# A change to a kernel

A Trainium2 kernel in Tile. Each change is traced through the code before it is run; then its result is given, and at the end why.

## The inputs

From the reference program:

~~~python
D_MODEL = 1024
BATCH = 1
SEQ = 256
DEPTH = 1
POOL_WINDOWS = (2, 4, 8, 16)
POOL_GROUPS = len(POOL_WINDOWS)
POOL_WIDTH = D_MODEL // 2
POOL_GROUP_DIM = POOL_WIDTH // POOL_GROUPS
ATTN_HEADS = 8
HEAD_DIM = 64
ATTN_WIDTH = ATTN_HEADS * HEAD_DIM
MOBA_BLOCK = 256
MOBA_TOPK = 3
MOBA_Q_CHUNK = 64
ROPE_THETA = 500000.0
ROT_DIM = HEAD_DIM // 4
N_BRANCHES = 2
IN_PROJ_WIDTH = POOL_WIDTH + 3 * ATTN_WIDTH + N_BRANCHES * D_MODEL
PEER_HEADS = 8
PEER_NKEYS = 128
PEER_EXPERTS = PEER_NKEYS * PEER_NKEYS
PEER_QDIM = 256
PEER_HALF = PEER_QDIM // 2
PEER_TOPK = 16
PEER_TOKEN_CHUNK = 128
EPS = 1e-6
NEG = -1e30
CHUNK = 64
N_HEADS_A = 8
N_HEADS_B = 8
D_A = N_HEADS_A * HEAD_DIM
D_B = N_HEADS_B * HEAD_DIM
D_MIX = D_A + D_B
N_LEFT_CHUNKS = 8
BAND_CHUNKS = N_LEFT_CHUNKS + 1
REL_CLIP = 128
Q_BLOCK = 128
D_FF = 2816
CONV_WIDTH = 3
LN_EPS = 1e-5
DEEPNORM_ALPHA = (2.0 * DEPTH) ** 0.25
DEEPNORM_BETA = (8.0 * DEPTH) ** -0.25
PROJ_COLS = 3 * D_A + N_HEADS_A + 3 * D_B
def setup_inputs(seed=0):
    out = dict(first_inputs(seed))
    for name, value in second_inputs(seed + 1).items():
        if name != "x":
            out[name + "_2"] = value
    return out
def setup_inputs(seed=0):
    import zlib
    import numpy as np
    out = dict(_drawn_inputs(seed))
    spreads = {}
    factors = {'b_ada': 4.549,
     'norm_mix_g': 8.0,
     'pool_scale': 3.049,
     'norm_ffn_g': 18.483,
     'norm_final_g': 2.731,
     'b_forget_2': 37.784,
     'rel_bias_2': 3.541,
     'ln1_b_2': 2.828,
     'conv_b_2': 6.493,
     'ln2_b_2': 2.839}
    for name, (base, spread) in spreads.items():
        noise = np.random.default_rng([zlib.crc32(name.encode()), seed]).standard_normal(out[name].shape)
        drawn = base * np.exp(spread * noise) if base else spread * noise
        out[name] = __import__('jax').numpy.asarray(drawn.astype(out[name].dtype))
    for name, factor in factors.items():
        out[name] = (out[name] * factor).astype(out[name].dtype)
    return out
~~~

## The kernel

This version passes the check below. Parts that the changes do not touch are left out, as marked.

~~~python
from contextlib import ExitStack
import concourse.bass as bass
import concourse.tile as tile
from concourse import mybir
from concourse._compat import with_exitstack
F32 = mybir.dt.float32
F32R = mybir.dt.float32r
I32 = mybir.dt.int32
U32 = mybir.dt.uint32
AF = mybir.ActivationFunctionType
OP = mybir.AluOpType
AX = mybir.AxisListType
T, D = 256, 1024
KC = D // 128
NKEY = 128
NH, K = 8, 16
BIG = 1e30
EPS = 1e-6
LN_EPS = 1e-5
ALPHA = 2.0 ** 0.25
D_FF = 2816
FC = D_FF // 128
class Weights:
    def __init__(self, nc, pool, blocks, raw_ahead, split_ahead):
        self.nc, self.pool, self.blocks = nc, pool, blocks
        self.raw_ahead, self.split_ahead = raw_ahead, split_ahead
        self.raw, self.parts, self.ring, self.n_raw, self.n_split = {}, {}, set(), 0, 0
        self.elsewhere = set()
        self.limit, self.queue = len(blocks), nc.sync
    def _tile(self, i, tag, dt, bufs):
        a, b = self.blocks[i][1]
        t = self.pool.tile([128, 1056], dt, tag=tag, name=tag, bufs=bufs)
        return t[:, :a * b].rearrange("p (a b) -> p a b", a=a)
    def _split(self, i):
        raw = self.raw[i]
        if not self.blocks[i][2]:
            self.parts[i] = raw
            return
        hi = self._tile(i, "hi", F32R, self.split_ahead)
        lo = self._tile(i, "lo", F32R, self.split_ahead)
        self.nc.scalar.copy(hi, raw)
        self.nc.vector.tensor_tensor(lo, raw, hi.bitcast(F32), op=OP.subtract)
        self.parts[i] = (hi, lo)
        self.ring.discard(i)
    def place(self, i, t):
        a, b = self.blocks[i][1]
        self.raw[i] = t[:, :a * b].rearrange("p (a b) -> p a b", a=a)
        self.queue.dma_start(self.raw[i], self.blocks[i][0])
    def prefetch(self, upto=None):
        upto = min(len(self.blocks) if upto is None else upto, self.limit)
        while self.n_raw < upto and (self.n_raw in self.elsewhere or len(self.ring) < self.raw_ahead):
            i = self.n_raw
            if i not in self.elsewhere:
                self.raw[i] = self._tile(i, "raw", F32, self.raw_ahead)
                self.queue.dma_start(self.raw[i], self.blocks[i][0])
                self.ring.add(i)
            self.n_raw += 1
    def ensure(self, first, upto):
        self.ring = {i for i in self.ring if i >= first}
        self.prefetch()
        while self.n_split < min(upto, self.n_raw):
            self._split(self.n_split)
            self.n_split += 1
            self.prefetch()
    def get(self, i, ahead=None):
        self.ensure(i, i + (ahead or self.split_ahead))
        return self.parts.pop(i)
class Steps:
    def __init__(self, *gens):
        self.gens = list(gens)
    def run(self, n=1):
        for _ in range(n):
            while self.gens:
                try:
                    next(self.gens[0])
                    break
                except StopIteration:
                    self.gens.pop(0)
    def drain(self):
        while self.gens:
            self.run()
@with_exitstack
def fused_blocks_kernel(ctx: ExitStack, tc: tile.TileContext, a, out: bass.AP):
    nc = tc.nc
    ctx.enter_context(tc.manual_schedule())
    const = ctx.enter_context(tc.tile_pool(name="const", bufs=1))
    big = ctx.enter_context(tc.tile_pool(name="big", bufs=1))
    wpool = ctx.enter_context(tc.tile_pool(name="wpool", bufs=1))
    ps = ctx.enter_context(tc.tile_pool(name="ps", bufs=1, space=bass.MemoryType.PSUM))
    def slot(tag, name, dt=F32):
        return big.tile([128, 2064 if tag in "CD" else 2048], dt, tag=tag, name=name)[:, 0:2048]
    def slot3(tag, name, a_, dt=F32):
        return slot(tag, name, dt).rearrange("p (a b) -> p a b", a=a_)
    mm_pool = []
    def open_mm():
        mm_es = ExitStack()
        mm_pool[:] = [mm_es, mm_es.enter_context(tc.tile_pool(name="mm", bufs=2, space=bass.MemoryType.PSUM))]
    def close_mm():
        mm_pool[0].close()
    def mm_tile():
        return mm_pool[1].tile([128, 512], F32, tag="mm", name="mm")
    def aux_tile(name="aux"):
        return ps.tile([128, 512], F32, tag="aux", name=name, bufs=2)
    def mm3(o, lh, ll, rh, rl, first, last):
        nc.tensor.matmul(o, lh, rh, start=first, stop=False)
        nc.tensor.matmul(o, lh, rl, start=False, stop=False)
        nc.tensor.matmul(o, ll, rh, start=False, stop=last)
    def keep_clock(o, x, n):
        for _ in range(n):
            nc.tensor.matmul(o, x[:, 0, 0:128], x[:, 0:2, :], start=True, stop=True)
    def split(hi, lo, src):
        nc.scalar.copy(hi, src)
        nc.vector.tensor_tensor(lo, src, hi.bitcast(F32), op=OP.subtract)
    blocks, W = [], {}
    def block(src, shape, do_split=True):
        blocks.append((src, shape, do_split))
        return len(blocks) - 1
    def cols(key, w, c0, n):
        src = w[:, c0:c0 + n].rearrange("(k p) f -> p k f", p=128)
        W[key] = [block(src[:, k:k + 4], (4, n)) for k in range(0, w.shape[0] // 128, 4)]
    def add_dot(n):
        W["dot", n] = block(a["w_ada_t"][n * 128:(n + 1) * 128].rearrange("p (o f) -> p o f", o=1), (1, 1024), False)
    def add_ada(g, kc, half):
        c0 = g * 2048 + half * 1024
        W["ada", g, kc, half] = block(a["w_ada"][0][kc * 128:(kc + 1) * 128, c0:c0 + 1024]
                                      .rearrange("p (o f) -> p o f", o=2), (2, 512), False)
    def in_block(j, g):
        src = a["w_in"][0][g * 512:(g + 1) * 512, j * 256:(j + 1) * 256].rearrange("(k p) f -> p k f", p=128)
        W.setdefault(("in", j), []).append(block(src, (4, 256)))
    FIRST, ADA_STEPS = (2, 3, 4, 5, 6, 7), (2, 2)
# ... lines 131 to 162 left out
            for kc in (2 * j - 2, 2 * j - 1):
                W["down", kc] = block(w_down[kc * 128:(kc + 1) * 128].rearrange("p (o f) -> p o f", o=1), (1, 1024))
    ws = Weights(nc, wpool, blocks, 7, 6)
    wq_blocks = [i for j in range(8) for i in W["wq", j]]
    WQ_SLOTS = {"G": 4, "K": 14, "J": 6, "I": 2}
    IN_SLOTS = {'A': [(0, 0), (0, 1)]}
    ws.elsewhere = {wq_blocks[first + n] for first in WQ_SLOTS.values() for n in range(2)}
    ws.elsewhere |= {W["in", j][g] for slot_blocks in IN_SLOTS.values() for j, g in slot_blocks}
    def place(tag):
        first = WQ_SLOTS[tag]
        t = slot3(tag, "wq" + tag, 2)
        for n in range(2):
            ws.place(wq_blocks[first + n], t[:, n])
    side, ada_side = [Steps()], [Steps()]
    def ends(outs, i, kc, n):
        return kc == 0 and i == 0, kc == n - 1 and i == len(outs) - 1
    def token_major(key, acts, outs, steps=(1, 1), shared=True, evac=None):
        n = len(W[key]) * 4
        for g, i in enumerate(W[key]):
            w = ws.get(i)
            for t, o in enumerate(outs):
                ts = slice(t * 128, (t + 1) * 128)
                for k in range(4):
                    kc = 4 * g + k
                    h, l = acts(kc)
                    mm3(o, h[:, ts], l[:, ts], w[0][:, k, :], w[1][:, k, :], *(ends(outs, t, kc, n) if shared else (kc == 0, kc == n - 1)))
            if evac and i == W[key][-1]:
                evac()
            ada_side[0].run(ADA_STEPS[g])
            side[0].run(steps[g])
    def feature_major(key, acts, outs, steps=(1, 1), evac=None):
        n = len(W[key]) * 4
        for g, i in enumerate(W[key]):
            w = ws.get(i)
            for f, o in enumerate(outs):
                fs = slice(f * 128, (f + 1) * 128)
                for k in range(4):
                    kc = 4 * g + k
                    h, l = acts(kc)
                    mm3(o, w[0][:, k, fs], w[1][:, k, fs], h, l, *ends(outs, f, kc, n))
            if evac and i == W[key][-1]:
                evac()
            ada_side[0].run(ADA_STEPS[g])
            side[0].run(steps[g])
    def parts(hi, lo):
        return lambda kc: (hi[:, kc, :], lo[:, kc, :])
    def halves(o):
        return [o[:, 0:256], o[:, 256:512]]
    def pair3(o):
        return o.rearrange("p (c t) -> p c t", c=2)
    c_col = const.tile([128, 2, KC], F32, name="c_col")
    nc.sync.dma_start(c_col[:, 0], a["c_t"])
    ada_buf = slot3("A", "ada_buf", 2)
    c_all, ada_out = ada_buf[:, 0], ada_buf[:, 1]
    nc.sync.dma_start(c_all, a["c"].to_broadcast([128, D]))
    xT = slot3("B", "xT", KC)
    nc.sync.dma_start(xT, a["x_t"])
    vcol = const.tile([128, 76], F32, name="vcol")
    nc.sync.dma_start(vcol, a["cols1"])
    ws.prefetch(6)
    ident = const.tile([128, 128], F32, name="ident")
    nc.scalar.dma_start(ident, a["ident"])
    es = ExitStack()
    tmp = es.enter_context(tc.tile_pool(name="tmp1", bufs=2))
    pp = es.enter_context(tc.tile_pool(name="pp1", bufs=1, space=bass.MemoryType.PSUM))
    open_mm()
    ones = const.tile([128, 128], F32, name="ones")
    nc.vector.memset(ones, 1.0)
    eps_t = const.tile([128, 2], F32, name="eps_t")
    nc.vector.memset(eps_t[:, 0:1], EPS)
    nc.vector.memset(eps_t[:, 1:2], LN_EPS)
    nc.scalar.activation(ada_out, c_all, AF.Sigmoid)
    nc.vector.tensor_tensor(c_all, c_all, ada_out, op=OP.mult)
    nc.scalar.activation(c_col[:, 1], c_col[:, 0], AF.Sigmoid)
    G_MIX, P_SCALE, G_FFN, G_FIN = 48, 56, 60, 68
    modc = const.tile([128, 48], F32, name="modc")
    def square_sums(o, sq, dcs):
        for dc in dcs:
            for t in range(2):
                nc.tensor.matmul(o[:, t:t + 1], sq[:, dc, t * 128:(t + 1) * 128], ones[:, 0:1],
                                 start=dc == 0 and t == 0, stop=dc == KC - 1 and t == 1)
    def rstd_rows(o, rstd):
        nc.scalar.activation(rstd, o[:, 0:2], AF.Sqrt, bias=eps_t[:, 0:1], scale=1.0 / D)
        nc.vector.reciprocal(rstd, rstd)
        rows = o[:, 128:384]
        for t in range(2):
            nc.tensor.matmul(rows[:, t * 128:(t + 1) * 128], rstd[:, t:t + 1].to_broadcast([128, 128]), ident,
                             start=t == 0, stop=t == 1)
        return rows
    TILES = (slice(0, 128), slice(128, 384))
    def softmax(tmp, negs):
        sums = []
        for neg in negs:
            st = tmp.tile([128, 4], F32, tag="mnsm", name="mnsm", bufs=4)
            mn, sm = st[:, 0:2], st[:, 2:4]
            for i, s in enumerate(TILES):
                nc.vector.tensor_reduce(mn[:, i:i + 1], neg[:, s], axis=AX.X, op=OP.min)
            for i, s in enumerate(TILES):
                nc.scalar.activation(neg[:, s], neg[:, s], AF.Exp, bias=mn[:, i:i + 1], scale=-1.0,
                                     accum_out=sm[:, i:i + 1])
            sums.append(sm)
        for eng, neg, sm in zip((nc.gpsimd, nc.vector), negs, sums):
            nc.vector.reciprocal(sm, sm)
            for i, s in enumerate(TILES):
                eng.tensor_scalar(neg[:, s], neg[:, s], sm[:, i:i + 1], None, op0=OP.mult)
    def attention(pp, tmp, qT, kT, v, finish_logits, y_hi, y_lo, pairs=range(4), y_bufs=1):
        p, pts = {}, {}
        def scores(c):
            sc = [pp.tile([128, 512], F32, tag="s", name="sc", bufs=2)[:, 0:384] for _ in range(2)]
            for o, ts, ks in ((TILES[0], slice(0, 128), slice(0, 128)), (TILES[1], slice(128, 256), slice(0, 256))):
                for b in range(2):
                    r = slice(64 * b, 64 * b + 64)
                    nc.tensor.matmul(sc[b][:, o], qT[r, c, ts], kT[r, c, ks], start=True, stop=True)
            p[c] = [tmp.tile([128, 384], F32, tag="p", name="p", bufs=4) for _ in range(2)]
            for b in range(2):
                finish_logits(2 * c + b, p[c][b], sc[b])
            softmax(tmp, p[c])
        def transposes(c):
            pts[c] = []
            for x in p.pop(c):
                pt = pp.tile([128, 512], F32, tag="s", name="pt", bufs=2)[:, 0:384]
                for n in range(3):
                    nc.tensor.transpose(pt[:, n * 128:(n + 1) * 128], x[:, n * 128:(n + 1) * 128], ident)
                pts[c].append(tmp.tile([128, 384], F32, tag="pts", name="pts", bufs=2))
                nc.scalar.copy(pts[c][-1], pt)
        def values(c):
            yp = pp.tile([128, 256], F32, tag="y", name="yp", bufs=y_bufs)
            w = pts.pop(c)
            for o, kt, ps_ in ((slice(0, 256), 0, slice(0, 256)), (slice(128, 256), 1, slice(256, 384))):
                for b in range(2):
                    r = slice(64 * b, 64 * b + 64)
                    nc.tensor.matmul(yp[r, o], v[:, kt, (2 * c + b) * 64:(2 * c + b + 1) * 64], w[b][:, ps_],
                                     start=kt == 0, stop=kt == 1, tile_position=(0, 64 * b))
            split(y_hi[:, c, :], y_lo[:, c, :], yp)
        a_, b_, c_, d_ = pairs
        for steps in (((scores, a_),), ((scores, b_),), ((transposes, a_),), ((values, a_),), ((scores, c_),),
                      ((transposes, b_),), ((values, b_), (scores, d_)), ((transposes, c_),), ((values, c_),),
                      ((transposes, d_),), ((values, d_),)):
            for f, c in steps:
                f(c)
            yield
    sq = slot3("E", "sq", KC)
    rstd = const.tile([128, 2], F32, name="rstd")
    nc.scalar.activation(sq, xT, AF.Square)
    xn = slot3("F", "xn", KC)
    def mod_dot(n):
        w = ws.get(W["dot", n], 1)
        nc.vector.scalar_tensor_tensor(ada_out, w[:, 0], 1.0, c_all, op0=OP.mult, op1=OP.mult, accum_out=modc[:, n:n + 1])
    mod_row = {}
    def modulation():
        for g in (1, 2):
            mp = pp.tile([128, 512], F32, tag="o", name="mp")
            for kc in range(KC):
                for half in range(2):
                    w = ws.get(W["ada", g, kc, half])
                    for n in range(2):
                        j = 2 * half + n
                        nc.tensor.matmul(mp[32 * j:32 * j + 32, :], c_rep[:, kc, :], w[:, n, :],
                                         start=kc == 0, stop=kc == KC - 1, tile_position=(0, 32 * j))
                    if (kc, half) == (KC - 1, 1):
                        mod_row[g] = tmp.tile([128, 512], F32, tag="modrow", name="modrow", bufs=1)
                        nc.vector.tensor_copy(mod_row[g], mp)
                    if (g, kc, half) == (2, 1, 0):
                        mod_columns(1)
                    yield
    def mod_columns(g):
        mt = aux_tile("mt")
        for b in range(4):
            nc.tensor.transpose(mt[:, b * 128:(b + 1) * 128], mod_row[g][:, b * 128:(b + 1) * 128], ident)
        v = mt.rearrange("p (b j r) -> p j b r", b=4, j=4)[:, :, :, 0]
        s = slice(16 * g, 16 * g + 16)
        nc.vector.tensor_tensor(modc[:, s].rearrange("p (j b) -> p j b", j=4), v,
                                vcol[:, s].rearrange("p (j b) -> p j b", j=4), op=OP.add)
    A1 = const.tile([128, KC], F32, name="A1")
    def subtract(lo, full, hi):
        nc.vector.tensor_tensor(lo, full, hi.bitcast(F32), op=OP.subtract)
    def affine_split(his, los, fulls, srcs, scales, biases, between=None):
        last = None
        for hi, lo, f, src, scale, bias in zip(his, los, fulls, srcs, scales, biases):
            nc.scalar.activation(hi, src, AF.Identity, bias=bias, scale=scale)
            nc.vector.tensor_scalar(f, src, scale, bias, op0=OP.mult, op1=OP.add)
            if last:
                subtract(*last)
            last = (lo, f, hi)
            if between:
                next(between, None)
        subtract(*last)
    def blocks_of(t):
        return [t[:, kc, :] for kc in range(KC)]
    def columns(t, c0=0):
        return [t[:, c0 + kc:c0 + kc + 1] for kc in range(KC)]
    hh, hl = slot3("C", "hh", KC, F32R), slot3("D", "hl", KC, F32R)
    full = (tmp.tile([128, 256], F32, tag="mtmp", name="mtmp", bufs=2) for _ in range(KC))
    qk = slot3("G", "qk", 8)
    qT, kT = qk[:, 0:4, :], qk[:, 4:8, :]
    uv = slot3("H", "uv", 4)
    utok, vtok = uv[:, 0:2, :], uv[:, 2:4, :]
    h_parts = parts(hh, hl)
    first_ps = [mm_tile(), mm_tile()] + [pp.tile([128, 512], F32, tag=tag, name="first_ps", bufs=bufs)
                                         for tag, bufs in (("o", 1), ("y", 1), ("s", 2), ("s", 2))]
    raws, turned = slot3("E", "qk_raw", 4), slot3("F", "qk_turned", 4)
    def turn(n):
        for i, k in ((0, 8), (8, 0)):
            dst, src = (t[:, n:n + 2].rearrange("(b p) j f -> b p j f", b=2) for t in (turned, raws))
            eng = (nc.gpsimd, nc.scalar)[i // 8]
            for b in range(2):
                eng.dma_start(dst[b, i:i + 8], src[b, k:k + 8])
    def rope(n):
        t, dst = pair3(turned[:, n]), qk[:, 2 * n:2 * n + 2, :]
        nc.vector.tensor_tensor(t, t, cs[:, 1:2, :].to_broadcast([128, 2, 256]), op=OP.mult)
        nc.vector.tensor_tensor(dst, pair3(raws[:, n]), cs[:, 0:1, :].to_broadcast([128, 2, 256]), op=OP.mult)
        nc.vector.tensor_tensor(dst, dst, t, op=OP.add)
    for g in range(2):
        ks = slice(4 * g, 4 * g + 4)
        for kc in range(4 * g, 4 * g + 4):
            mod_dot(8 + kc)
            mod_dot(kc)
            if kc == 2:
                sq_ps = aux_tile()
                square_sums(sq_ps, sq, range(KC))
                rs = rstd_rows(sq_ps, rstd)
            if kc in (3, 4):
                nc.vector.tensor_tensor(xn[:, ks], xT[:, ks], rs[:, None, :].to_broadcast([128, 4, 256]), op=OP.mult)
        for c0 in (4 * g, 8 + 4 * g):
            nc.vector.tensor_tensor(modc[:, c0:c0 + 4], modc[:, c0:c0 + 4], vcol[:, c0:c0 + 4], op=OP.add)
        nc.vector.scalar_tensor_tensor(A1[:, ks], modc[:, 8 + 4 * g:12 + 4 * g], 1.0,
                                       vcol[:, G_MIX + 4 * g:G_MIX + 4 * g + 4], op0=OP.add, op1=OP.mult)
        if g == 1:
            for tag, slot_blocks in IN_SLOTS.items():
                t = slot3(tag, "w_in" + tag, 2)
                for n, (j, half) in enumerate(slot_blocks):
                    ws.place(W["in", j][half], t[:, n])
        affine_split(blocks_of(hh)[ks], blocks_of(hl)[ks], full, blocks_of(xn)[ks], columns(A1)[ks], columns(modc)[ks],
                     (ws.ensure(W["in", FIRST[0]][g], W["in", FIRST[0]][g] + n) for n in (0, 0, 1, 1)))
        if g == 0:
            rope_c = slot("J", "rope_c")
            cs = rope_c[:, 0:512].rearrange("p (a b) -> p a b", a=2)
            nc.scalar.dma_start(cs, a["rope"])
        if g == 1:
            nc.gpsimd.memset(turned, 0.0)
            nc.vector.tensor_tensor(c_col[:, 0], c_col[:, 0], c_col[:, 1], op=OP.mult)
            c_rep = tmp.tile([128, KC, 32], F32, name="c_rep", bufs=1)
            nc.vector.tensor_copy(c_rep, c_col[:, 0, :, None].to_broadcast([128, KC, 32]))
        for j, o in zip(FIRST, first_ps):
            w = ws.get(W["in", j][g])
            for i, oi in enumerate(halves(o)):
                for k in range(4):
                    kc = 4 * g + k
                    h, l = h_parts(kc)
                    if j < 6:
                        fs = slice(i * 128, (i + 1) * 128)
                        mm3(oi, w[0][:, k, fs], w[1][:, k, fs], h, l, *ends(halves(o), i, kc, KC))
                    else:
                        ts = slice(i * 128, (i + 1) * 128)
                        mm3(oi, h[:, ts], l[:, ts], w[0][:, k, :], w[1][:, k, :], *ends(halves(o), i, kc, KC))
            if g == 0 and j == FIRST[-1]:
                keep_clock(aux_tile(), hh, 14)
            if g == 1:
                if j in (5, 7):
                    for n in range(2):
                        rope(j - 5 + n)
                if j < 6:
                    nc.scalar.activation(raws[:, j - 2], o, AF.Copy, scale=-0.125 if j < 4 else 1.0)
                    if j in (3, 5):
                        turn(j - 3)
                else:
                    nc.scalar.copy(vtok[:, :, (j - 6) * 256:(j - 5) * 256], pair3(o))
    cmask = const.tile([128, 384], F32, name="cmask")
    nc.sync.dma_start(cmask, a["cmask"])
    pool_c = slot("K", "pool_c")
    band, pw = (pool_c[:, c].rearrange("p (g f) -> p g f", g=4) for c in (slice(0, 1536), slice(1536, 2048)))
    nc.sync.dma_start(band, a["band"])
# ... lines 435 to 438 left out
    def token_block(j, dst):
        o = mm_tile()
        token_major(("in", j), h_parts, halves(o))
        c0 = (j % 2) * 256
        nc.scalar.copy(dst[:, :, c0:c0 + 256], pair3(o))
    def causal_logits(h, neg, sc):
        nc.vector.tensor_tensor(neg, sc, cmask, op=OP.add)
    def two_parts(tag, name):
        t = slot3(tag, name, 8, F32R)
        return t[:, 0:4, :], t[:, 4:8, :]
    yh, yl = two_parts("I", "y_moba")
    poh, pol = two_parts("J", "y_pool")
    def pool_steps():
        df = {}
        for i in range(5):
            if i > 0:
                g = i - 1
                o = aux_tile("pl2")
                nc.tensor.matmul(o[:, :256], pw[:, g, :], df[g], start=True, stop=True)
                m = tmp.tile([128, 256], F32, tag="pm", name="pm")
                nc.scalar.activation(m, o[:, :256], AF.Copy, scale=vcol[:, P_SCALE + g:P_SCALE + g + 1])
                split(poh[:, g, :], pol[:, g, :], m)
            if i < 4:
                gs = slice(i * 128, (i + 1) * 128)
                o = aux_tile("pl")
                nc.tensor.matmul(o[:, 0:256], utok[:, 0, gs], band[:, i, 0:256], start=True, stop=False)
                nc.tensor.matmul(o[:, 128:256], utok[:, 1, gs], band[:, i, 256:384], start=False, stop=True)
                df[i] = tmp.tile([128, 256], F32, tag="df", name="df")
# ... lines 467 to 472 left out
    for j in range(8, 16):
        o = mm_tile()
        fc, b = (2 * (j - 8)) % 8, (j - 8) // 4
        def evac():
            if j == 11:
                nc.scalar.activation(gate[0][:, 0:6], gate[0][:, 0:6], AF.Sigmoid)
            nc.scalar.activation(gate[b][:, fc:fc + 2, :], pair3(o), AF.Copy if j < 11 else AF.Sigmoid)
        feature_major(("in", j), h_parts, halves(o), evac=evac)
    side[0].drain()
    warm = const.tile([128, 1], F32, name="warm")
    nc.scalar.activation(warm, eps_t[:, 0:1], AF.Sqrt)
    mh, ml = slot3("H", "mh", KC, F32R), slot3("A", "ml", KC, F32R)
    for j in range(4):
        m = []
        for n, (key, y) in enumerate((("bp", parts(poh, pol)), ("ba", parts(yh, yl)))):
            o = mm_tile()
            feature_major((key, j), y, halves(o))
            t = tmp.tile([128, 2, 256], F32, tag=("rtmp", "qraw")[n], name=f"m{n}")
# ... lines 491 to 497 left out
    A2 = const.tile([128, KC], F32, name="A2")
# ... lines 499 to 501 left out
    xah, xal = (big.tile([128, KC, 258], F32R, tag=tag, name=name) for tag, name in (("C", "xah"), ("D", "xal")))
    for n in range(2):
        split(xah[:, :, 256 + n], xal[:, :, 256 + n], shift2)
    sq_ps = aux_tile("sq_ps2")
    for j in range(4):
        o = mm_tile()
        feature_major(("out", j), parts(mh, ml), halves(o))
        if j < 2:
# ... lines 510 to 521 left out
    rs = const.tile([128, 256], F32, name="rs")
# ... lines 523 to 526 left out
    pp = es.enter_context(tc.tile_pool(name="pp2", bufs=1, space=bass.MemoryType.PSUM))
    open_mm()
    kp = es.enter_context(tc.tile_pool(name="kp", bufs=2))
    iota16 = const.tile([128, 16], F32, name="iota16")
    nc.gpsimd.iota(iota16, pattern=[[1, 16]], base=0, channel_multiplier=0, allow_small_or_imprecise_dtypes=True)
    scores, experts, gsm = {}, {}, {}
    def queries(h):
        first = W["wq", h][0]
        w = [ws.get(first, 2), ws.get(first + 1, 1)]
        qv = kp.tile([128, 512], F32, tag="qv", name="qv", bufs=1)
        cq = kp.tile([128, 2], F32, tag="cq", name="cq")
        def product(f, o, kcs):
            for kc in kcs:
                wh, wl = (p[:, kc % 4, f * 128:(f + 1) * 128] for p in w[kc // 4])
                mm3(o, wh, wl, xah[:, kc, :], xal[:, kc, :], kc == 0, kc == KC - 1)
            if kc == KC - 1:
                nc.scalar.copy(cq[:, f:f + 1], o[:, 256:257])
        def shifted(f, o):
            q = qv[:, f * 256:(f + 1) * 256]
            nc.vector.tensor_tensor(q, o[:, 0:256], rs, op=OP.mult)
            nc.scalar.activation(q, q, AF.Identity, bias=cq[:, f:f + 1])
        o0 = (mm_tile() if h else aux_tile())[:, 0:258]
        product(0, o0, range(KC))
        yield
        o1 = mm_tile()[:, 0:258]
        product(1, o1, range(0, KC // 2))
        yield
# ... lines 554 to 557 left out
        yield
        sp = aux_tile("sp")
        for t in range(2):
            for f in range(2):
# ... lines 562 to 566 left out
        scores[h] = kp.tile([128, 4, 128], F32, tag="scores", name="scores", bufs=8)
        if h == 0:
            scores["first"] = sp3
        t0 = 2 if h == 0 else 0
        nc.scalar.copy(scores[h][:, t0:], sp3[:, t0:])
        yield
    def eight(lists, k0):
        for vals, idx, src in lists:
            nc.vector.max(vals[:, k0:k0 + 8], src)
        for vals, idx, src in lists:
            nc.vector.max_index(idx[:, k0:k0 + 8], vals[:, k0:k0 + 8], src)
    def replace(lists):
        for vals, idx, src in lists:
            nc.vector.match_replace(src, vals[:, 0:8], src, -3e38)
    def topk(t, h):
        s = scores["first" if (t, h) == (0, 0) else h][:, 2 * t:2 * t + 2]
        sv = kp.tile([128, 2, K], F32, tag="sv", name="sv")
        si = kp.tile([128, 2, K], U32, tag="si", name="si")
        cv = kp.tile([128, K], F32, tag="cv", name="cv")
        ci = kp.tile([128, K], U32, tag="ci", name="ci")
        lists = [(sv[:, i], si[:, i], s[:, i]) for i in range(2)]
        first = (t, h) == (0, 0)
        cand = kp.tile([128, K, K], F32, tag="cand", name="cand", bufs=1)
        flat = cand.rearrange("p a b -> p (a b)")
        sif = kp.tile([128, 2, K], F32, tag="sif", name="sif")
        def candidates(n):
            c = flat[:, 0:n * n].rearrange("p (a b) -> p a b", a=n)
            nc.vector.tensor_tensor(c, sv[:, 0, 0:n, None].to_broadcast([128, n, n]),
                                    sv[:, 1, None, 0:n].to_broadcast([128, n, n]), op=OP.add)
            nc.vector.tensor_copy(sif[:, :, 0:n], si[:, :, 0:n])
        rc = kp.tile([128, 2, K], U32, tag="rc", name="rc", bufs=1)
        rcf = kp.tile([128, 2, K], F32, tag="rcf", name="rcf", bufs=1)
        sel = kp.tile([128, 2, K], F32, tag="sel", name="sel")
        ex = kp.tile([128, K], I32, tag="ex", name="ex", bufs=3)
        experts[t, h] = ex
        def select(k0, n, bits=4):
# ... lines 603 to 608 left out
            eq = kp.tile([128, 2, n, K], F32, tag="eq", name="eq", bufs=1)[:, :, :, 0:m]
# ... lines 610 to 642 left out
        ng = kp.tile([128, 1], F32, tag="ng", name="ng")
        nc.vector.tensor_single_scalar(ng, cv[:, 0:1], -1.0, op=OP.mult)
        g = kp.tile([128, K], F32, tag="g", name="g", bufs=3)
        sm = kp.tile([128, 1], F32, tag="gs", name="gs")
# ... lines 647 to 652 left out
    def token_rows(o, src, t, c0, n):
        for i in range(n):
            nc.tensor.transpose(o[:, i * 128:(i + 1) * 128], src[:, c0 + i, t * 128:(t + 1) * 128], ident)
# ... lines 656 to 658 left out
    def gather(kind, unit, k):
        if k % 2 == 0:
            rows[kind] = slot3(tags[kind][counts[kind] % 3], kind + "rows", 2)
            counts[kind] += 1
        g = rows[kind][:, k % 2, :]
        nc.gpsimd.indirect_dma_start(out=g, out_offset=None, in_=tables[kind],
                                     in_offset=bass.IndirectOffsetOnAxis(ap=experts[unit][:, k:k + 1], axis=0))
        return g
    st = const.tile([128, 4], F32, name="st")
    def finish_tile(t, acc):
        y = slot3("F", "y_peer", 2)
        for n in range(2):
            s = slice(n * 512, (n + 1) * 512)
            x1 = aux_tile()
            token_rows(x1, xT, t, 4 * n, 4)
            nc.vector.tensor_tensor(y[:, 0, s], acc[:, s], gate2[:, s], op=OP.mult)
# ... lines 675 to 685 left out
        for n in range(2):
            o = aux_tile()
            for i in range(4):
                nc.tensor.transpose(o[:, i * 128:(i + 1) * 128], xin[:, t, (4 * n + i) * 128:(4 * n + i + 1) * 128], ident)
# ... lines 690 to 708 left out
    h2rows = pp.tile([128, 1024], F32, tag="h2", name="h2rows")
# ... lines 710 to 714 left out
    dot = kp.tile([128, 1024], F32, tag="dot", name="dot", bufs=1)
    more_queries = Steps(*(queries(h) for h in range(1, NH)))
    units = [(t, h) for t in range(2) for h in range(NH)]
    HK = K // 2
    runs = [(unit, half) for unit in units for half in range(2)]
    wgts = {}
    act = None
    for n, run in enumerate(runs + [None]):
        prev = runs[n - 1] if n else None
        if run:
            unit, half = run
            after = units[n // 2 + 1] if n // 2 + 1 < len(units) else None
            if half == 0:
                act = kp.tile([128, K], F32, tag="act", name="act")
                if after and n:
                    next_topk = Steps(topk(*after))
            if n == 14:
                ws.ensure(first_in2, first_in2 + 2)
                close_mm()
                pp_rows = es.enter_context(tc.tile_pool(name="pp_rows", bufs=1, space=bass.MemoryType.PSUM))
                h2rows_1 = pp_rows.tile([128, 1024], F32, name="h2rows_1")
                token_rows(h2rows_1, h2T, 1, 0, KC)
            if run == ((1, 0), 0):
                h2rows = h2rows_1
        if n == 12:
            xin = slot3("L", "xin", 2)
            gates = slot3("K", "gates", 2)
            gate2, gfin = gates[:, 0], gates[:, 1]
            for dst, src in ((gate2, modc[:, 40:48]), (gfin, vcol[:, G_FIN:G_FIN + 8])):
                for c in range(0, KC, 4):
                    o = aux_tile()
                    for i in range(4):
                        nc.tensor.transpose(o[:, i * 128:(i + 1) * 128],
                                            src[:, c + i:c + i + 1].to_broadcast([128, 128]), ident)
                    nc.scalar.copy(dst[:, c * 128:(c + 4) * 128], o)
        if prev and prev[0][1] == 0 and prev[1] == 0:
            acc = pp.tile([128, 1024], F32, tag=("acc", "h2")[prev[0][0]], name="acc")
        for k in range(HK):
            if run:
                u = ahead.pop(0) if ahead else gather("u", unit, half * HK + k)
            if prev:
                v = gather("v", prev[0], prev[1] * HK + k)
            if run:
                nc.vector.scalar_tensor_tensor(dot, u, 1.0, h2rows, op0=OP.mult, op1=OP.mult,
                                               accum_out=act[:, half * HK + k:half * HK + k + 1])
            if n == 0 or k % 2:
                more_queries.run(1 if n == 0 else 1)
            if n == 0 and k == 7:
                ws.ensure(wq_blocks[2], wq_blocks[8])
            if n == 0 and k == 6:
                next_topk.gens.append(topk(0, 1))
            next_topk.run(1 if n == 0 else 1 if n == 1 else 1)
            if prev:
                dg = kp.tile([128, 128], F32, tag="dg", name="dg", bufs=3)
                nc.scalar.activation(dg, ident, AF.Copy, scale=wgts[prev][:, k:k + 1])
                for c in range(2):
                    s = slice(c * 512, (c + 1) * 512)
                    nc.tensor.matmul(acc[:, s], dg, v[:, s], start=prev == ((prev[0][0], 0), 0) and k == 0,
                                     stop=prev == ((prev[0][0], NH - 1), 1) and k == HK - 1)
        if not run:
            ws.limit, ws.queue = len(blocks), nc.gpsimd
            ws.prefetch()
            ws.queue = nc.sync
        if run:
            if half == 1:
                next_topk.drain()
            w = kp.tile([128, HK], F32, tag="wgt", name="wgt")
            ks = slice(half * HK, (half + 1) * HK)
            nc.scalar.activation(w, act[:, ks], AF.Gelu)
            nc.vector.tensor_tensor(w, w, gsm[unit][:, ks], op=OP.mult)
            wgts[run] = w
        if n == len(runs) - 1:
            nc.scalar.activation(warm, eps_t[:, 0:1], AF.Sqrt)
        if prev == ((0, NH - 1), 1):
            xh, xl = slot3("C", "xh", KC, F32R), slot3("D", "xl", KC, F32R)
            next_topk.gens.append(finish_tile(0, acc))
    vab = slot3("H", "vab", 4)
    va, vb = vab[:, 0:2], vab[:, 2:4]
    x_parts = parts(xh, xl)
    vb_ps = pp.tile([128, 1024], F32, tag="acc", name="vb_ps")
    vb_blocks = [W["in2", c0] for c0 in in2_order[0:2]]
    ws.ensure(first_in2, first_in2 + 4)
    vb_w = [[ws.parts.pop(i) for i in b] for b in vb_blocks]
    def band_values(t):
        ts = slice(t * 128, (t + 1) * 128)
        for n in range(2):
            o = vb_ps[:, n * 512 + t * 256:n * 512 + (t + 1) * 256]
            for kc in range(KC):
                (h, l), (wh, wl) = x_parts(kc), (p[:, kc % 4, :] for p in vb_w[n][kc // 4])
                mm3(o, h[:, ts], l[:, ts], wh, wl, kc == 0 and t == 0, kc == KC - 1 and t == 1)
    finish = Steps(finish_tile(1, acc))
    finish.run(2)
    band_values(0)
    finish.drain()
    ws.ensure(first_in2, first_in2 + 6)
    band_values(1)
    for n in range(2):
        nc.scalar.copy(vb[:, :, n * 256:(n + 1) * 256], pair3(vb_ps[:, n * 512:(n + 1) * 512]))
    es.close()
    es = ExitStack()
    pp = es.enter_context(tc.tile_pool(name="pp3", bufs=1, space=bass.MemoryType.PSUM))
    open_mm()
    fp = es.enter_context(tc.tile_pool(name="fp", bufs=2))
    biases = [slot(tag, "bias")[:, :1536].rearrange("p (h s) -> p h s", h=4) for tag in "AF"]
    for i in range(2):
        nc.sync.dma_start(biases[i], a["bias"][:, 4 * i:4 * i + 4])
        for c in (64, 320):
            nc.gpsimd.memset(biases[i][0:64, :, c:c + 64], -BIG)
    tri = fp.tile([128, 128], F32, name="tri", bufs=1)
    nc.sync.dma_start(tri, a["tri"])
    bfg = fp.tile([128, 8], F32, name="bfg", bufs=1)
    nc.sync.dma_start(bfg, a["b_forget_2"].to_broadcast([128, 8]))
    col2 = const.tile([128, 192], F32, name="col2")
    nc.sync.dma_start(col2, a["cols2"])
    ccol = col2[:, 0:176].rearrange("p (a b) -> p a b", a=4)
    g_ln, b_ln = col2[:, 176:184], col2[:, 184:192]
    qka = slot3("E", "qka", 8)
    qkb = slot3("G", "qkb", 8)
    yah, yal = two_parts("I", "y_fox")
    ybh, ybl = two_parts("J", "y_band")
    ftok = fp.tile([128, 2, 8], F32, name="ftok", bufs=1)
    lf = fp.tile([128, 2, 8], F32, name="lf", bufs=1)
    ncum = fp.tile([128, 2, 8], F32, name="ncum", bufs=1)
    def features2(c0, dst, scale, steps=(0, 0)):
        o = mm_tile()
        feature_major(("in2", c0), x_parts, halves(o), steps,
                      evac=lambda: nc.scalar.activation(dst, pair3(o), AF.Copy, scale=scale))
    def tokens2(c0, dst, steps=(0, 0)):
        o = mm_tile()
        token_major(("in2", c0), x_parts, halves(o), steps, evac=lambda: nc.scalar.copy(dst, pair3(o)))
    def fox_logits(h, neg, sc):
        for i, c in enumerate(TILES):
            nc.vector.scalar_tensor_tensor(neg[:, c], sc[:, c], ncum[:, i, h:h + 1], decay[:, h, c], op0=OP.add, op1=OP.add)
    def band_logits(h, neg, sc):
        nc.vector.tensor_tensor(neg, sc, biases[h // 4][:, h % 4], op=OP.subtract)
    band_steps = attention(pp, fp, qkb[:, 0:4], qkb[:, 4:8], vb, band_logits, ybh, ybl, y_bufs=2)
    side[0] = Steps(band_steps)
    features2(1544, qkb[:, 0:2], -0.125)
    features2(2056, qkb[:, 4:6], 1.0, (0, 0))
    features2(1800, qkb[:, 2:4], -0.125, (1, 1))
    features2(2312, qkb[:, 6:8], 1.0, (1, 1))
    os_ = [mm_tile(), mm_tile()]
    def evac():
        for t in range(2):
            nc.vector.tensor_tensor(ftok[:, t], os_[t][:, 256:264], bfg, op=OP.add)
            (nc.scalar.copy, nc.vector.tensor_copy)[t](va[:, t, 256:512], os_[t][:, 0:256])
    token_major(("in2", 1280), x_parts, [o[:, 0:264] for o in os_], (1, 1), shared=False, evac=evac)
    sp_ = fp.tile([128, 2, 8], F32, name="sp_", bufs=1)
    nc.vector.scalar_tensor_tensor(sp_, ftok, -1.0, ftok, op0=OP.mult, op1=OP.max)
    nc.scalar.activation(sp_, sp_, AF.Exp, scale=-1.0)
    nc.scalar.activation(sp_, sp_, AF.Ln, bias=1.0)
    nc.vector.scalar_tensor_tensor(lf, ftok, 0.0, sp_, op0=OP.min, op1=OP.subtract)
    features2(256, qka[:, 2:4], -0.125, (1, 1))
    o = aux_tile("cum")
    nc.tensor.matmul(o[:, 0:8], tri, lf[:, 0], start=True, stop=True)
    nc.tensor.matmul(o[:, 8:16], ones, lf[:, 0], start=True, stop=False)
    nc.tensor.matmul(o[:, 8:16], tri, lf[:, 1], start=False, stop=True)
    nc.scalar.activation(ncum, o[:, 0:16].rearrange("p (t h) -> p t h", t=2), AF.Copy, scale=-1.0)
    o = aux_tile("cum_rows")
    nc.tensor.matmul(o[0:8, 0:128], lf[:, 0], tri, start=True, stop=True)
    nc.tensor.matmul(o[0:8, 128:256], lf[:, 0], ones, start=True, stop=False)
    nc.tensor.matmul(o[0:8, 128:256], lf[:, 1], tri, start=False, stop=True)
    cum_rows = fp.tile([8, 256], F32, name="cum_rows", bufs=1)
    nc.scalar.copy(cum_rows, o[0:8, 0:256])
    dr = es.enter_context(tc.tile_pool(name="dr", bufs=1, space=bass.MemoryType.DRAM))
    cum_dram = dr.tile([8, 256], F32, name="cum_dram")
    nc.sync.dma_start(cum_dram, cum_rows)
    decay = fp.tile([128, 8, 384], F32, name="decay", bufs=1)
    nc.sync.dma_start(decay[:, :, 0:128], cum_dram[None, :, 0:128].to_broadcast([128, 8, 128]))
    nc.sync.dma_start(decay[:, :, 128:384], cum_dram[None, :, :].to_broadcast([128, 8, 256]))
    for h in (4, 6, 0, 2):
        nc.gpsimd.tensor_tensor(decay[:, h:h + 2], decay[:, h:h + 2], cmask[:, None, :].to_broadcast([128, 2, 384]), op=OP.add)
    features2(768, qka[:, 6:8], 1.0, (1, 1))
    side[0].gens += [attention(pp, fp, qka[:, 0:4], qka[:, 4:8], va, fox_logits, yah, yal, pairs=(2, 3, 0, 1), y_bufs=2)]
    features2(0, qka[:, 0:2], -0.125, (1, 1))
    features2(512, qka[:, 4:6], 1.0, (1, 1))
    tokens2(1024, va[:, :, 0:256], (1, 1))
    lnp = [slot3(tag, f"ln{i}", 2) for i, tag in enumerate(("K", "B"))]
    for i, (g, b) in enumerate((("ln1_g_2", "ln1_b_2"), ("ln2_g_2", "ln2_b_2"))):
        nc.sync.dma_start(lnp[i][:, 0], a[g].to_broadcast([128, D]))
        nc.sync.dma_start(lnp[i][:, 1], a[b].to_broadcast([128, D]))
    mixed = [[aux_tile(), aux_tile()], [mm_tile(), mm_tile()]]
    def out2(g, j, t, w, y, order):
        ts = slice(t * 128, (t + 1) * 128)
        for k in order:
            h, l = y(k)
            mm3(mixed[t][j // 2][:, (j % 2) * 256:(j % 2 + 1) * 256], h[:, ts], l[:, ts], w[0][:, k, :], w[1][:, k, :],
                g == 1 and j % 2 == 0 and k == 0, g == 0 and j % 2 == 1 and k == 1)
    for j in range(4):
        w = ws.get(W["out2", 1, j])
        for t in range(2):
            out2(1, j, t, w, parts(ybh, ybl), (0, 1, 2, 3))
            side[0].run()
    side[0].drain()
    def row_stats(fp, bs):
        mv = fp.tile([128, 4], F32, tag="mv", name="mv")
        nc.vector.bn_aggr(mv[:, 0:2], bs.rearrange("p a b -> p (a b)"))
        nc.scalar.activation(mv[:, 2:3], mv[:, 1:2], AF.Sqrt, bias=eps_t[:, 1:2])
        return mv
    r1 = slot3("E", "r1", 2)
    xm = slot3("H", "xm", 2)
    xh2, xl2 = slot3("C", "xh2", KC, F32R), slot3("D", "xl2", KC, F32R)
    bs = fp.tile([128, 2, 2, 6], F32, name="bs", bufs=1)
    nc.scalar.activation(warm, eps_t[:, 0:1], AF.Sqrt)
    col_halves = [slice(n * 512, (n + 1) * 512) for n in range(2)]
    def residual(r, x, o, t, n, bs):
        s = col_halves[n]
        nc.vector.scalar_tensor_tensor(r[:, t, s], x[:, t, s], ALPHA, o, op0=OP.mult, op1=OP.add)
        nc.vector.bn_stats(bs[:, t, n], r[:, t, s])
    def to_features(t, n, o):
        ts = slice(t * 128, (t + 1) * 128)
        for k in range(4):
            nc.tensor.transpose(o[:, k * 128:(k + 1) * 128], xm[:, t, (4 * n + k) * 128:(4 * n + k + 1) * 128], ident)
        return lambda: split(xh2[:, 4 * n:4 * n + 4, ts], xl2[:, 4 * n:4 * n + 4, ts], o.rearrange("p (k t) -> p k t", k=4))
    def layer_norm(dst, r, t, mv, gb, n, between=None):
        s = col_halves[n]
        nc.vector.scalar_tensor_tensor(dst[:, t, s], r[:, t, s], mv[:, 0:1], gb[:, 0, s], op0=OP.subtract, op1=OP.mult)
        if between:
            between()
        if n == 0:
            nc.vector.reciprocal(mv[:, 2:3], mv[:, 2:3])
        nc.vector.scalar_tensor_tensor(dst[:, t, s], dst[:, t, s], mv[:, 2:3], gb[:, 1, s], op0=OP.mult, op1=OP.add)
    def norm_columns(mv):
        nc.vector.reciprocal(mv[:, 2:3], mv[:, 2:3])
        nc.vector.scalar_tensor_tensor(mv[:, 3:4], mv[:, 0:1], -1.0, mv[:, 2:3], op0=OP.mult, op1=OP.mult)
    def layer_norm_gpsimd(dst, r, t, mv, gb, n):
        s = col_halves[n]
        nc.scalar.activation(dst[:, t, s], r[:, t, s], AF.Identity, bias=mv[:, 3:4], scale=mv[:, 2:3])
        nc.gpsimd.tensor_tensor(dst[:, t, s], dst[:, t, s], gb[:, 0, s], op=OP.mult)
        nc.gpsimd.tensor_tensor(dst[:, t, s], dst[:, t, s], gb[:, 1, s], op=OP.add)
    def layer_norm_vector(dst, r, t, mv, gb, n):
        s = col_halves[n]
        nc.vector.scalar_tensor_tensor(dst[:, t, s], r[:, t, s], mv[:, 0:1], gb[:, 0, s], op0=OP.subtract, op1=OP.mult)
        nc.vector.scalar_tensor_tensor(dst[:, t, s], dst[:, t, s], mv[:, 2:3], gb[:, 1, s], op0=OP.mult, op1=OP.add)
    i0 = W["out2", 0, 0]
    w = [ws.get(i0 + j, 6 - j) for j in range(4)]
    y_parts = parts(yah, yal)
    for j in range(4):
        out2(0, j, 0, w[j], y_parts, (2, 3))
    for j in range(4):
        out2(0, j, 0, w[j], y_parts, (0, 1))
        if j % 2:
            residual(r1, xin, mixed[0][j // 2], 0, j // 2, bs)
    mv = row_stats(fp, bs[:, 0])
    norm_columns(mv)
    layer_norm_gpsimd(xm, r1, 0, mv, lnp[0], 1)
    layer_norm_vector(xm, r1, 0, mv, lnp[0], 0)
    for j in range(4):
        out2(0, j, 1, w[j], y_parts, (2, 3, 0, 1))
        if j % 2:
            residual(r1, xin, mixed[1][j // 2], 1, j // 2, bs)
        if j > 1:
            finish_split = to_features(0, j - 2, pp.tile([128, 512], F32, tag="s", name="x0T", bufs=2))
            if j == 2:
                finish_split()
    keep_clock(pp.tile([128, 512], F32, tag="y", name="unread", bufs=2), yah, 14)
    mv = row_stats(fp, bs[:, 1])
    layer_norm(xm, r1, 1, mv, lnp[0], 0, finish_split)
    splits = [to_features(1, 0, aux_tile())]
    layer_norm(xm, r1, 1, mv, lnp[0], 1)
    splits.append(to_features(1, 1, aux_tile()))
    for finish_split in splits:
        finish_split()
    close_mm()
    es.close()
    es = ExitStack()
    pp = es.enter_context(tc.tile_pool(name="pp4", bufs=1, space=bass.MemoryType.PSUM))
    open_mm()
    fp = es.enter_context(tc.tile_pool(name="fp4", bufs=2))
    down = [[pp.tile([128, 512], F32, tag=f"down{t}{n}", name=f"down{t}{n}") for n in range(2)] for t in range(2)]
    def conv(o, c, tag):
        u = fp.tile([128, 2, 256], F32, tag=tag, name=tag)
        for f in range(2):
            src, dst = o[:, f * 256:(f + 1) * 256], u[:, f, :]
            nc.scalar.activation(dst, src, AF.Identity, bias=ccol[:, 3, c + f:c + f + 1],
                                 scale=ccol[:, 2, c + f:c + f + 1])
            for n in (1, 2):
                nc.vector.scalar_tensor_tensor(dst[:, n:], src[:, :256 - n], ccol[:, 2 - n, c + f:c + f + 1],
                                               dst[:, n:], op0=OP.mult, op1=OP.add)
        return u
# ... lines 995 to 997 left out
    bs = fp.tile([128, 2, 2, 6], F32, name="bs", bufs=1)
    y = {}
    def down_proj(kc, w, tiles=(0, 1), column_halves=(0, 1)):
        yh_, yl_ = y[kc // 2]
        for t in tiles:
            ts = slice((kc % 2) * 256 + t * 128, (kc % 2) * 256 + (t + 1) * 128)
            for n in column_halves:
                ns = slice(n * 512, (n + 1) * 512)
                mm3(down[t][n], yh_[:, ts], yl_[:, ts], w[0][:, 0, ns], w[1][:, 0, ns], kc == 0, kc == FC - 1)
    for j in range(FC // 2 + 1):
        us = []
        if j < FC // 2:
            for part in range(2):
                o = mm_tile()
                feature_major(("up", j, part), x2_parts, halves(o))
                us.append(conv(o, part * FC + 2 * j, f"u{part}"))
# ... lines 1014 to 1035 left out
        if j < FC // 2:
            nc.scalar.activation(us[1], us[1], AF.Gelu_apprx_tanh)
            nc.vector.tensor_tensor(us[0], us[0], us[1], op=OP.mult)
            y[j] = [fp.tile([128, 512], F32R, tag=n, name=n) for n in ("yh", "yl")]
# ... lines 1040 to 1042 left out
_NAMES = ["c", "w_ada", "w_in", "pool_w", "w_branch_pool", "w_branch_attn", "w_out", "peer_wq", "peer_u", "peer_v", "w_in_2", "b_forget_2", "w_out_2", "ln1_g_2", "ln1_b_2", "w_up_2",
# ... lines 1044 to 1071 left out
def kernel(**inputs):
# ... lines 1073 to 1093 left out
    aps = {n: nc.dram_tensor(f"in_{n}_dram", v.shape, _mybir.dt.from_np(v.dtype), kind="ExternalInput").ap()
           for n, v in arrays.items()}
    o = nc.dram_tensor("out_0_dram", (1, T, D), _mybir.dt.from_np(np.dtype("float32")), kind="ExternalOutput").ap()
# ... lines 1097 to 1101 left out
~~~

## The check

Each version is built for the chip and then run in the instruction-level simulator with its race detector on. The run must end, and the outputs must be finite and agree with the reference within bounds. A version can fail by a data race, a semaphore race, a deadlock, NaN or inf, wrong values, a read of memory that it has not written, or a refusal by the build. The simulator fills memory that was never written with NaN and refuses most reads of bytes that still belong to an earlier tile. Tile gives a tile its slot at its first write; tiles of one tag take their slots in the order in which the code first writes them, while other ready work may be reordered; a deadlock over slots is found when the kernel is built.

## Change 1, to the kernel above

~~~diff
--- before.py
+++ after.py
@@ -295,8 +295,8 @@
                                      start=kt == 0, stop=kt == 1, tile_position=(0, 64 * b))
             split(y_hi[:, c, :], y_lo[:, c, :], yp)
         a_, b_, c_, d_ = pairs
-        for steps in (((scores, a_),), ((scores, b_),), ((transposes, a_),), ((values, a_),), ((scores, c_),),
-                      ((transposes, b_),), ((values, b_), (scores, d_)), ((transposes, c_),), ((values, c_),),
+        for steps in (((scores, a_),), ((scores, b_),), ((transposes, a_),), ((values, a_), (scores, c_)),
+                      ((transposes, b_),), ((values, b_),), ((transposes, c_), (scores, d_)), ((values, c_),), (),
                       ((transposes, d_),), ((values, d_),)):
             for f, c in steps:
                 f(c)
@@ -850,10 +850,10 @@
     band_steps = attention(pp, fp, qkb[:, 0:4], qkb[:, 4:8], vb, band_logits, ybh, ybl, y_bufs=2)
     side[0] = Steps(band_steps)
     features2(1544, qkb[:, 0:2], -0.125)
-    features2(2056, qkb[:, 4:6], 1.0, (0, 0))
+    features2(2056, qkb[:, 4:6], 1.0, (0, 1))
     features2(1800, qkb[:, 2:4], -0.125, (1, 1))
     features2(2312, qkb[:, 6:8], 1.0, (1, 1))
-    os_ = [mm_tile(), mm_tile()]
+    os_ = [aux_tile(), aux_tile()]
     def evac():
         for t in range(2):
             nc.vector.tensor_tensor(ftok[:, t], os_[t][:, 256:264], bfg, op=OP.add)
~~~

### Trace

1. Hunks. (a) `attention`'s step list: `scores(c_)` moves into step 4, `scores(d_)` into step 7 after `transposes(c_)`, step 9 becomes `()`. It touches tags `p` (4), `s` (2), `pts` (2), `y`, `mnsm` (4), and what `scores` reads of `qT`/`kT`. (b) `features2(2056, ...)` steps go from (0, 0) to (0, 1), so the generator starts one trip earlier. (c) `os_` moves from tag `mm` to tag `aux`, two PSUM banks each.

2. Slots under (a). Step 1 takes `p` 1-2 and step 2 takes 3-4. Step 3 reads pair a and step 4 re-takes its slots for c. Step 5 reads b and step 7 re-takes those for d, after `transposes(c_)`. Tag `pts`: ta, va, tb, vb, tc, vc, td, vd still alternate. Tag `s` tiles are consumed by `finish_logits` or by `nc.scalar.copy(pts[c][-1], pt)` within the same call. `mnsm` tiles are used up inside `softmax`. No circular wait appears, and `()` simply yields, so the list still has 11 yields.

3. First call (MoBA). Do its q, k and v exist before any step? `rope(j - 5 + n)` for j = 5 and 7 writes `qk[:, 0:8]`, and `vtok` is filled for j = 6, 7, all in the `FIRST` loop, which precedes the following projection blocks. The lines that create this generator are left out, but the printed producers all come first in the text. The earlier `scores(c_)` reads only `qk` there.

4. Second call (band), counted by trips. `feature_major` visits g = 0 and 1, two blocks of four k each (`vb_w[n][kc // 4]` shows the same pairing for `in2`). On the last block `evac()` runs, then `side[0].run(steps[g])`.
   - 1544: (0, 0), no steps; evac writes `qkb[:, 0:2]`.
   - 2056: g=0 runs 0. At g=1 evac writes `qkb[:, 4:6]`, then step 1 is `scores(0)`, reading `qkb[:, 0]` and `qkb[:, 4]`. Both are written.
   - 1800: g=0 runs step 2, `scores(1)`, reading `qkb[:, 1]` and `qkb[:, 5]`, written. At g=1 evac writes `qkb[:, 2:4]`, then step 3 is `transposes(0)`.
   - 2312: g=0 runs step 4, now `((values, a_), (scores, c_))`.

5. Does `scores(2)` find its keys at 2312, g=0? It issues `nc.tensor.matmul(sc[b][:, o], qT[r, c, ts], kT[r, c, ks], ...)` with c=2 and `kT = qkb[:, 4:8]`, so it reads `qkb[:, 6]`. The sole writer is `features2(2312, qkb[:, 6:8], 1.0, (1, 1))`, through `if evac and i == W[key][-1]: evac()`. At g=0 that condition is false; evac comes one trip later, with only half of the contraction accumulated so far. The query side, `qkb[:, 2]`, is written.

6. Could something else supply those bytes? `qkb = slot3("G", "qkb", 8)` is a new tile on tag G, which takes its slot at 1544's evac. Earlier tag G held `qk` and a `wq` placement, and those contents belong to earlier tiles. Nothing under the name `qkb` writes chunk 6 before this matmul. Dependencies are recorded in code order, so the later evac becomes a write after the read and cannot be pulled ahead of it. The suspicion holds: the matmul reads a region its tile has never written.

7. Comparison with the old schedule. There 1800 ran steps 1-2 and 2312 ran steps 3-4 (`transposes`, `values`), with `scores(2)` as step 5 at 1280 g=0, after evac of 2312. Either (a) or (b) alone matters here: with (a) and no (b), step 4 falls at 2312 g=1, after evac. The two together open the fault.

8. Hunk (c). `os_` takes both `aux` banks; `o[:, 0:264]` fits in 512 fp32. The band steps during 1280 are 6 and 7, which use tags `s`, `y`, `p` and `pts`, none of them `aux`. `evac` reads both tiles, and the next `aux_tile("cum")` waits on those reads. Each `os_` tile has its own `start` at kc == 0 in its own bank (`shared=False`), so no group clears another's bits, which the Trainium skill (PSUM) says `first_mm` would do within a bank and quadrant. Closed.

9. Fox call. Band now finishes by 768 g=1 (1+2+2+2+2+2 = 11). Fox step 1 runs at `features2(0)` g=0: `scores(2)` reads `qka[:, 2]` and `qka[:, 6]`, written by 256 and 768. Step 2 reads `[3]` and `[7]`. Step 4 falls at 512 g=1 after evac: `values(2)` reads `va` columns 256:384, from the 1280 evac, and `scores(0)` reads `qka[:, 0]` and `qka[:, 4]`, both written by then. Sound, though step 4 has no spare trip.

10. Weighing. The pools, PSUM banks and fox order hold. The certain fault, on any schedule, is the band `scores(2)` reading `qkb[:, 6]` one trip before its evac. The bytes are either unwritten or an earlier tile's, and the simulator refuses such a read before wrong values can be compared. The forecast is a failure by reading memory not yet written for this tile.

Verdict before the run: it reads memory that it has not written, or goes out of bounds (chance of passing: 3 in 100).

### Result

The version read memory that it had not written, or went out of bounds.

~~~text
RuntimeError: Attempt to read data for sbuf tensor qkb_7146 (id: 1192) accessed memory that's potentially conflicting with
  - vrows_6930 (line 91, id: 1162)
~~~

## Trying a fix

Steps 5 and 6 found this: qkb_7146 (id 1192) is the unwritten `qkb[:, 6]`; vrows_6930 (id 1162, line 91) owns its bytes. Only step 4's timing must move: `(0, 2)` runs it after 2312's evac, keeping the early start and merged list.

~~~diff
--- before.py
+++ after.py
@@ -853,5 +853,5 @@
     features2(2056, qkb[:, 4:6], 1.0, (0, 1))
     features2(1800, qkb[:, 2:4], -0.125, (1, 1))
-    features2(2312, qkb[:, 6:8], 1.0, (1, 1))
+    features2(2312, qkb[:, 6:8], 1.0, (0, 2))
     os_ = [aux_tile(), aux_tile()]
     def evac():
~~~

`scores(2)` now follows the evac that writes `qkb[:, 6:8]`. Band step 5 follows in the same trip, so every later step keeps its traced place and band still ends at 768. Both steps take `s`, `p` and `pts` slots that work already issued releases, and fox inputs are written in time. The left-out MoBA driver and the `aux` move are the remaining risk; it is small. Chance of passing: 91 in 100.

The patched version passed the check.

The run confirms that `(0, 2)` cures the order in the simulator; the patched version was not run on a chip. The early start at 2056 and the merged step list both stay. The price is that the first trip of 2312 carries no band step and the second carries two. Moving `scores(c_)` back to its own step 5 is another place to mend. The `aux` hunk passed together with the rest.

## Why change 1 failed

The rule is this: Tile orders conflicting accesses as the code writes them, so a read issued before its producer cannot wait for it. Before the change, `scores(c_)` stood as its own step 5 and the generator started at 1800, which placed the read after the evac. A chip would be harmed too: the matmul would take stale rows as keys, and nothing recomputes those scores.

The trace in hindsight. The forecast was right. Step 5 decided it, on the trip count of step 4 and the bytes of step 6.

Step 7 is false where it says "Either (a) or (b) alone matters here". By the count, each alone is safe at this point. With (a) only, `scores(2)` runs at 2312 g=1 after evac. With (b) only, step 4 is `values` and `scores(2)` is step 5, again at 2312 g=1 after evac. The patched version keeps both and moves the trip.

Step 6 lists `qk` and a `wq` placement for tag G; the message shows `vrows` there too, likely through left-out tags. Step 3 rested partly on the left-out creation of the first generator. The pass of the patched version settles that doubt and the `aux` banks of step 8 for the simulator.

To carry over. When a generator of side work starts earlier or has its steps merged or moved, recount which trip each step lands on and check that the evac writing each chunk it reads has already been issued, including that evac runs only on a projection's last trip.
